# A change to a kernel

A Trainium2 kernel in raw Bass. Each change is traced through the code before it is run; then its result is given, and at the end why.

## The inputs

From the reference program:

~~~python
D_MODEL = 1024
BATCH = 1
SEQ = 2048
DEPTH = 1
CHUNK = 64
N_MEM = 256
ROPE_THETA = 10000.0
EPS = 1e-6
NEG = -1e30
SWA_HEADS = 8
SWA_KV_HEADS = 2
SWA_GROUP = SWA_HEADS // SWA_KV_HEADS
SWA_HEAD_DIM = 64
SWA_WINDOW = 128
SWA_WIN_CHUNKS = SWA_WINDOW // CHUNK
MLA_HEADS = 4
MLA_Q_RANK = 192
MLA_KV_RANK = 128
MLA_NOPE_DIM = 64
MLA_ROPE_DIM = 32
MLA_QK_DIM = MLA_NOPE_DIM + MLA_ROPE_DIM
MLA_V_DIM = 64
MLA_QBLOCK = 128
MEM_HEADS = 4
MEM_HEAD_DIM = 64
COL_SWA_Q = SWA_HEADS * SWA_HEAD_DIM
COL_SWA_K = SWA_KV_HEADS * SWA_HEAD_DIM
COL_SWA_V = SWA_KV_HEADS * SWA_HEAD_DIM
COL_MLA_Q = MLA_Q_RANK
COL_MLA_KV = MLA_KV_RANK
COL_MLA_KR = MLA_ROPE_DIM
COL_MEM_Q = MEM_HEADS * MEM_HEAD_DIM
COL_SIZES = (COL_SWA_Q, COL_SWA_K, COL_SWA_V, COL_MLA_Q, COL_MLA_KV, COL_MLA_KR, COL_MEM_Q)
D_IN = sum(COL_SIZES)
SPLIT_POINTS = tuple(int(v) for v in np.cumsum(COL_SIZES)[:-1])
D_FF = 4 * D_MODEL
kernel_name = "hybrid_swa_mla_memxattn_block"
def setup_inputs(seed: int = 0) -> dict:
    key = jax.random.key(seed)
    ks = jax.random.split(key, 24)
    f32 = jnp.float32
    def w(k, shape, fan_in):
        return jax.random.normal(k, shape, f32) * (fan_in ** -0.5)
    def gain(k, shape):
        return 1.0 + 0.02 * jax.random.normal(k, shape, f32)
    L = DEPTH
    return {
        "x": jax.random.normal(ks[0], (BATCH, SEQ, D_MODEL), f32),
        "mem": jax.random.normal(ks[1], (BATCH, N_MEM, D_MODEL), f32),
        "g_attn": gain(ks[2], (L, D_MODEL)),
        "w_in": w(ks[3], (L, D_MODEL, D_IN), D_MODEL),
        "swa_q_norm": gain(ks[4], (L, SWA_HEAD_DIM)),
        "swa_k_norm": gain(ks[5], (L, SWA_HEAD_DIM)),
        "swa_sinks": 0.5 * jax.random.normal(ks[6], (L, SWA_HEADS), f32),
        "mla_q_a_norm": gain(ks[7], (L, MLA_Q_RANK)),
        "mla_w_uq": w(ks[8], (L, MLA_Q_RANK, MLA_HEADS * MLA_QK_DIM), MLA_Q_RANK),
        "mla_kv_a_norm": gain(ks[9], (L, MLA_KV_RANK)),
        "mla_w_ukv": w(ks[10], (L, MLA_KV_RANK, MLA_HEADS * (MLA_NOPE_DIM + MLA_V_DIM)), MLA_KV_RANK),
        "mla_q_norm": gain(ks[11], (L, MLA_QK_DIM)),
        "mla_k_norm": gain(ks[12], (L, MLA_QK_DIM)),
        "mem_norm": gain(ks[13], (L, D_MODEL)),
        "mem_w_kv": w(ks[14], (L, D_MODEL, 2 * MEM_HEADS * MEM_HEAD_DIM), D_MODEL),
        "mem_q_norm": gain(ks[15], (L, MEM_HEAD_DIM)),
        "mem_k_norm": gain(ks[16], (L, MEM_HEAD_DIM)),
        "w_o": w(ks[17], (L, MIX_WIDTH, D_MODEL), MIX_WIDTH),
        "g_ffn": gain(ks[18], (L, D_MODEL)),
        "w_ff1": w(ks[19], (L, D_MODEL, D_FF), D_MODEL),
        "w_ff2": w(ks[20], (L, D_FF, D_MODEL), D_FF),
    }
def setup_inputs(seed=0):
    import zlib
    import numpy as np
    out = dict(_drawn_inputs(seed))
    spreads = {}
    factors = {'g_attn': 8.0,
     'swa_q_norm': 8.0,
     'swa_k_norm': 8.0,
     'swa_sinks': 8.0,
     'mla_q_a_norm': 8.0,
     'mla_kv_a_norm': 8.0,
     'mla_q_norm': 8.0,
     'mla_k_norm': 8.0,
     'mem_norm': 8.0,
     'mem_q_norm': 8.0,
     'mem_k_norm': 8.0,
     'g_ffn': 9.482}
    for name, (base, spread) in spreads.items():
        noise = np.random.default_rng([zlib.crc32(name.encode()), seed]).standard_normal(out[name].shape)
        drawn = base * np.exp(spread * noise) if base else spread * noise
        out[name] = __import__('jax').numpy.asarray(drawn.astype(out[name].dtype))
    for name, factor in factors.items():
        out[name] = (out[name] * factor).astype(out[name].dtype)
    return out
~~~

## The kernel

This version passes the check below. Parts that the changes do not touch are left out, as marked.

~~~python
from contextlib import ExitStack
import numpy as np
import concourse.bass as bass
from concourse import mybir
ALU = mybir.AluOpType
ACT = mybir.ActivationFunctionType
AX = mybir.AxisListType
F32 = mybir.dt.float32
F32R = mybir.dt.float32r
P = 128
SEQ, DM, FF = 2048, 1024, 4096
NMEM = 256
# ... lines 13 to 16 left out
THETA = 10000.0
# ... lines 18 to 36 left out
def rope_table():
    parts = []
    for d in (SD, LR):
        inv = (1.0 / (THETA ** (np.arange(0, d, 2, dtype=np.float32) / np.float32(d)))).astype(np.float32)
# ... lines 41 to 43 left out
    return np.ascontiguousarray(np.concatenate(parts, axis=1))
# ... lines 45 to 54 left out
def wait(eng, sem, value, alone=True):
    if not isinstance(value, int) or value > 0:
        eng.wait_ge(sem, value)
    if alone and not isinstance(value, int) and eng.engine in ALONE:
        eng.sem_inc(ALONE[eng.engine], 1)
class Chain:
    def __init__(self, eng, sem, n, per_tile):
        self.eng, self.sem, self.n, self.per, self.k = eng, sem, n, per_tile, 0
# ... lines 63 to 70 left out
    def end(self):
# ... lines 72 to 77 left out
def products(pe, out, parts, st=None, first=True, last=True):
# ... lines 79 to 91 left out
UQ = 512
# ... lines 93 to 96 left out
def rings(nc, ctx, base):
    R = dict(at=base)
    def sb(name, shape):
        R[name] = nc.alloc_sbuf_tensor_at(f"a_{name}", shape, F32R, offset=R["at"])
        R["at"] += 4 * int(np.prod(shape[1:]))
# ... lines 102 to 107 left out
    for name, n in (("kp", KP), ("k", KR), ("v", VR), ("q", RQ), ("ql", RL)):
        R[name + "_loaded"] = [ctx.enter_context(nc.semaphore(f"a_{name}_loaded{b}")) for b in range(n)]
    R["front_m_stored"], R["front_lv_stored"] = (ctx.enter_context(nc.semaphore(f"p_{n}_stored")) for n in ("m", "lv"))
    for n in ("l", "mo"):
        R[f"front_{n}_stored"] = [ctx.enter_context(nc.semaphore(f"p_{n}_stored{b}")) for b in range(2)]
    R["k_filled"] = ctx.enter_context(nc.semaphore("a_k_filled"))
# ... lines 114 to 134 left out
def first_loads(sp, R, S, ns):
    for n in ns:
# ... lines 137 to 141 left out
        sp.dma_start(R["q_hi"][0:D + 1 if x == "mem" else D, n, :].bitcast(F32), queries(S, x, h)[:, 0:UQ]).then_inc(R["q_loaded"][n], 16)
        if n < RL:
            sp.dma_start(R["q_lo"][0:2 * D if x == "mem" else D, n, :].bitcast(F32), queries_low(S, x, h)[:, 0:UQ]).then_inc(R["ql_loaded"][n], 16)
# ... lines 145 to 151 left out
def early_visits(nc, ctx, A, S, R, x_at):
    def at(name, shape, off, dt=F32):
        return nc.alloc_sbuf_tensor_at(f"e_{name}", shape, dt, offset=off)
    sems = []
    def sem(name):
        sems.append(nc.alloc_semaphore(f"e_{name}"))
        return sems[-1]
    KB, HC = 1024, DM // 2
# ... lines 160 to 193 left out
    def split_w_lo(eng, k, done):
        eng.wait_ge(w_hi_done, k + 1)
        eng.tensor_tensor(w_lo[:, k, :], raw[k][:, :], w_hi[:, k, :].bitcast(F32), ALU.subtract).then_inc(done, 1)
# ... lines 197 to 201 left out
    def split_m_lo(eng, v, done):
        eng.wait_ge(m_hi_done, v + 1)
        eng.tensor_tensor(m_lo[v % 2][:, :, :], swa[v % 2][:, :, :], m_hi[v % 2][:, :, :].bitcast(F32), ALU.subtract).then_inc(done, 1)
# ... lines 205 to 228 left out
    def add(dve, bank, v, a):
        dve.wait_ge(y_made, 2 * v + a + 1)
        dve.wait_ge(x_loaded[v], 16)
        part = x2[v][:, a * HC:(a + 1) * HC]
        dve.tensor_tensor(part, bank, part, ALU.add).then_inc(added, 1)
    def all_stored(eng):
        eng.wait_ge(stored, 16 * NE)
    return dict(w_hi=w_hi, w_lo=w_lo, load_raw=load_raw, load_swa=load_swa, load_x=load_x, store=store, split_w_hi=split_w_hi,
# ... lines 237 to 239 left out
                all_stored=all_stored, store_last=store_last, sems=sems, end=m_at)
def opening(nc, c, sb, sem, ident, A, S, W, x, x_loaded, at, xT_hi1, xT_lo1, banks):
# ... lines 242 to 245 left out
    KB = 1024
# ... lines 247 to 270 left out
    v_hi_done, ones_made, v_lo_done = sem("mem_v_hi_done"), sem("mem_ones_made"), sem("mem_v_lo_done")
# ... lines 272 to 290 left out
    def sync_stores(sp):
# ... lines 292 to 297 left out
        sp.wait_ge(ones_made, 3)
# ... lines 299 to 303 left out
    def gpsimd_means(pool):
        for b in range(NMT):
            pool.wait_ge(squared, b + 1)
            pool.tensor_scalar(stat[b][:, 0:1], stat[b][:, 0:1], 1.0 / DM, EPS, ALU.mult, ALU.add).then_inc(averaged, 1)
            pool.wait_ge(averaged, b + 1)
            pool.tensor_tensor(stat[b][:, 0:1], stat[b][:, 0:1], half[:, 0:1], ALU.pow).then_inc(rms, 1)
        for b in range(NMT):
            pool.wait_ge(k_summed, b + 1)
            pool.tensor_scalar(stat[b][:, 4:8], stat[b][:, 4:8], 1.0 / MD, EPS, ALU.mult, ALU.add).then_inc(k_averaged, 1)
            pool.wait_ge(k_averaged, b + 1)
            pool.tensor_tensor(stat[b][:, 4:8], stat[b][:, 4:8], half[:, 0:4], ALU.pow).then_inc(k_rms, 1)
    def scalar(ac):
# ... lines 316 to 319 left out
        for k in range(KD):
            ac.wait_ge(w_loaded[k // (KD // 2)], 16)
            ac.activation(w_hi[:, k, :], w_raw[:, k, :], ACT.Copy, scale=g_mem[:, k:k + 1]).then_inc(w_hi_done, 1)
    def scalar_weights(ac, x_squared):
        ac.wait_ge(x_squared, 1)
        ac.wait_ge(g_col_loaded, 16)
        for k in range(KD):
            ac.wait_ge(in_loaded[k], 16)
            ac.activation(W["in_hi"][:, k, :], in_raw[:, k, :], ACT.Copy, scale=g_col[:, k:k + 1]).then_inc(in_hi_done, 1)
# ... lines 329 to 333 left out
        for b in range(NMT):
            ac.wait_ge(made, b + 1)
            ac.wait_ge(rms, NMT)
            ac.activation(kv[:, b, :], pM[b], ACT.Copy, scale=stat[b][:, 0:1]).then_inc(kept, 1)
# ... lines 338 to 345 left out
    def vector(dve):
        for b in range(NMT):
            dve.wait_ge(mT_hi_done, b + 1)
            dve.tensor_tensor(mT_lo[b][:, :, :], pT[b], mT_hi[b][:, :, :].bitcast(F32), ALU.subtract).then_inc(mT_lo_done, 1)
        for k in range(KD):
            dve.wait_ge(w_hi_done, k + 1)
            dve.scalar_tensor_tensor(out=w_lo[:, k, :], in0=w_raw[:, k, :], scalar=g_mem[:, k:k + 1],
                                     in1=w_hi[:, k, :].bitcast(F32), op0=ALU.mult, op1=ALU.subtract).then_inc(w_lo_done, 1)
    def vector_weights(dve):
        for k in range(KD):
            dve.wait_ge(in_hi_done, k + 1)
            dve.scalar_tensor_tensor(out=W["in_lo"][:, k, :], in0=in_raw[:, k, :], scalar=g_col[:, k:k + 1],
                                     in1=W["in_hi"][:, k, :].bitcast(F32), op0=ALU.mult, op1=ALU.subtract).then_inc(in_lo_done, 1)
        dve.wait_ge(k_gain_loaded, 32)
        dve.tensor_tensor(k_gain[:, 0, :], k_gain[:, 0, :], k_gain[:, 1, :], ALU.mult).then_inc(gain_made, 1)
# ... lines 361 to 364 left out
        for e in range(2):
            dve.memset(v_out[:, :, :, e, MD:].bitcast(F32), 1.0 - e).then_inc(ones_made, 1)
        dve.memset(k_lo[MD:MD + 1, :, :].bitcast(F32), 1.0).then_inc(ones_made, 1)
        dve.wait_ge(ones_made, 2)
        dve.tensor_tensor(v_out[:, :, :, 1, 0:MD], kv[:, :, MH * MD:].rearrange("p b (h d) -> p h b d", d=MD),
                          v_out[:, :, :, 0, 0:MD].bitcast(F32), ALU.subtract).then_inc(v_lo_done, 1)
        for b in range(NMT):
            dve.wait_ge(k_rms, b + 1)
            dve.tensor_tensor(kn[b][:, :, :], kv[:, b, 0:MH * MD].rearrange("p (h d) -> p h d", d=MD),
                              over_width(stat[b][:, 4:8], MD), ALU.mult).then_inc(k_scaled, 1)
        dve.wait_ge(gain_made, 1)
        for b in range(NMT):
            dve.wait_ge(k_scaled, b + 1)
            dve.tensor_tensor(kn[b][:, :, :], kn[b][:, :, :], over_heads(k_gain[:, 0, :], MH), ALU.mult).then_inc(k_normed, 1)
    def vector_keys(dve):
        for b in range(NMT):
            dve.wait_ge(k_hi_done, b + 1)
            dve.tensor_tensor(k_lo[0:MD, :, b * P:(b + 1) * P], pK[b], k_hi[:, :, b * P:(b + 1) * P].bitcast(F32), ALU.subtract).then_inc(k_lo_done, 1)
# ... lines 383 to 415 left out
def front(nc, ctx, ident, A, S, W, R, X, E):
# ... lines 417 to 425 left out
    with ExitStack() as c:
        def sb(name, shape, dt=F32):
            return c.enter_context(nc.sbuf_tensor("p_" + name, shape, dt))
        def ps(name, shape):
            return c.enter_context(nc.psum_tensor("p_" + name, shape, F32))
        def sem(name):
            sems.append(nc.alloc_semaphore("p_" + name))
            return sems[-1]
# ... lines 434 to 513 left out
        const_made, first_tops = sem("const_made"), sem("first_tops")
# ... lines 515 to 549 left out
        with nc.Block() as block:
# ... lines 551 to 662 left out
            def _(pool):
# ... lines 664 to 702 left out
                def split_values(t):
                    wait(pool, l_dve, (t.n - 1) * L_DVE)
                    pool.tensor_scalar(kr[:, t.b, :], proj[:, C_KR:C_MQ], 1.0, 1.0, ALU.mult, ALU.mult).then_inc(kr_kept, 1)
# ... lines 706 to 716 left out
                def scale_probs(t):
                    wait(pool, w_dve, (t.n + 1) * W_DVE)
                    pool.tensor_tensor(prob[:, :, 0:KEYS], prob[:, :, 0:KEYS], over_width(sums[:, :], KEYS), ALU.mult).then_inc(scaled, 1)
                def value_lows(t):
                    wait(pool, lv_hi_done, t.n + 1)
                    wait(pool, l_act, t.n * L_ACT + 3)
                    pool.tensor_tensor(lv[:, :, 1, 0:LV], lkv[:, :, LN:], lv[:, :, 0, 0:LV].bitcast(F32), ALU.subtract).then_inc(lv_lo_done, 1)
# ... lines 724 to 756 left out
                def body(i, s):
# ... lines 758 to 764 left out
                    if live(t, NT):
                        wait(pool, x_squared, t.n + 1)
                        pool.tensor_scalar(stat_x[t.b][:, 1:2], stat_x[t.b][:, 0:1], 1.0 / DM, EPS, ALU.mult, ALU.add).then_inc(x_rms, 1)
# ... lines 768 to 779 left out
            def _(ac):
                ac.preload_act_table(ACT.Exp)
                O["scalar"](ac)
                def prepare():
                    O["scalar_keys"](ac)
                    wait(ac, sink_loaded, 16)
                    for n in range(2):
                        for e in range(2):
                            half = slice(e * CHUNK, (e + 1) * CHUNK)
                            ac.activation(sink[half, n * HP:(n + 1) * HP], sink_raw[half, :].rearrange("p (k e) -> p k e", e=2)[:, :, e],
                                          ACT.Copy, scale=1.0 / SCALE).then_inc(sink_made, 1)
                    wait(ac, up_loaded, 16 * 3)
                    wait(ac, g_up_loaded, 16 * 3)
                    for k, (r, w) in enumerate(UP):
                        ac.activation(up_his[k][0:r, :], up_raw[k][0:r, :], ACT.Copy, scale=g_up[0:r, k:k + 1]).then_inc(up_hi, 1)
# ... lines 795 to 828 left out
                def scale_latents(t, turn):
# ... lines 830 to 832 left out
                    st.add(ac.activation(lat[:, 0:2, :].rearrange("p a q -> p (a q)")[:, 0:LQR], proj[:, C_QA:C_KVA], ACT.Copy,
                                         scale=stat[:, 14:15]))
# ... lines 835 to 846 left out
                def exponent(t):
                    wait(ac, w_dve, t.n * W_DVE + 4)
                    ac.activation(prob[:, :, 0:KEYS + 1], prob[:, :, 0:KEYS + 1], ACT.Exp, scale=SCALE).then_inc(exp_done, 1)
# ... lines 850 to 991 left out
            def _(dve):
                O["vector"](dve)
                def prepare():
# ... lines 995 to 997 left out
                    for k, (r, w) in enumerate(UP):
                        wait(dve, up_hi, k + 1)
                        dve.scalar_tensor_tensor(out=up_los[k][0:r, :], in0=up_raw[k][0:r, :], scalar=g_up[0:r, k:k + 1],
                                                 in1=up_his[k][0:r, :].bitcast(F32), op0=ALU.mult, op1=ALU.subtract).then_inc(up_lo, 1)
# ... lines 1002 to 1027 left out
                def prob_low(t):
                    wait(dve, p_hi_done, t.n + 1)
                    dve.tensor_tensor(p_lo[:, :, :], pD[:, :].rearrange("p (n q) -> p n q", n=2), p_hi[:, :, :].bitcast(F32),
                                      ALU.subtract).then_inc(p_lo_done, 1)
# ... lines 1032 to 1093 left out
                def latent_low(t, j, src, hi, lo):
                    wait(dve, l_hi_done, t.n * 2 + 1 + j)
                    dve.tensor_tensor(lo[j][:, :, :], src[:, 0:LC * P].rearrange("p (c q) -> p c q", q=P),
                                      hi[j][:, :, :].bitcast(F32), ALU.subtract).then_inc(l_lo_done, 1)
                def mem_low(t, src):
                    wait(dve, m_hi_done, t.n + 1)
                    dve.tensor_tensor(m_lo[:, :, :], src.rearrange("p (k q) -> p k q", q=P), m_hi[:, :, :].bitcast(F32),
                                      ALU.subtract).then_inc(m_lo_done, 1)
# ... lines 1102 to 1162 left out
                def body(i, s):
# ... lines 1164 to 1197 left out
                    if live(t, NT):
                        wait(dve, x_hi_done, t.n + 1)
                        dve.tensor_tensor(xT_lo[t.b][:, :, :], pG[:, :].rearrange("p (k q) -> p k q", q=P),
                                          xT_hi[t.b][:, :, :].bitcast(F32), ALU.subtract).then_inc(x_lo_done, 1)
# ... lines 1202 to 1217 left out
            def _(pe):
# ... lines 1219 to 1241 left out
                def score(t, before=None):
                    wait(pe, h_dve, (t.n + 1) * H_DVE)
                    wait(pe, h_act, (t.n + 1) * H_ACT)
                    for b in range(NB8):
                        n, hp = b // HP, b % HP
                        g = hp * 2 // SG
                        pick = slice(0, 3, 2) if n == 0 else slice(0, 2)
# ... lines 1249 to 1253 left out
                        pe.matmul(out, q, k_hi[t.b][:, g, pick, :], start=True, stop=False)
                        if mixes:
                            weigh_part(before, 2 * (b - ALONE_FIRST))
                        ins = pe.matmul(out, q, k_lo[t.b][:, g, pick, :], start=False, stop=True)
# ... lines 1258 to 1409 left out
    def last_stores(sp):
        rows, b = slice((NT - 1) * P, NT * P), (NT - 1) % 2
        for j, dst in enumerate((S["q_mla"], S["k_mla"])):
            for e, part in enumerate((last_hi, last_lo)):
                sp.dma_start(dst[e].rearrange("c p t -> p c t")[:, :, rows], part[j][:, :, :].bitcast(F32)).then_inc(l_stored[j], 16)
# ... lines 1415 to 1420 left out
KH = KD // 2
# ... lines 1422 to 1435 left out
def mlp(nc, ctx, F, A, S, out, bank):
# ... lines 1437 to 1440 left out
    def at(name, shape, off, dt=F32):
        return nc.alloc_sbuf_tensor_at(f"f_{name}", shape, dt, offset=base + off)
    def sem(name):
        return ctx.enter_context(nc.semaphore(f"f_{name}"))
    KB = 1024
# ... lines 1446 to 1538 left out
    def sum_w1(pool, u, half):
        raw, sums = w1_raw[u.par], w1_sum[u.par]
        a11_, a12_, a21_, a22_ = raw[:, 0, 0:KH, :], raw[:, 0, KH:, :], raw[:, 1, 0:KH, :], raw[:, 1, KH:, :]
        if half == 0:
# ... lines 1543 to 1546 left out
            pool.tensor_tensor(sums[:, 1, :, :], sums[:, 0, :, :], a11_, ALU.subtract).then_inc(w_summed, 1)
            return
        pool.tensor_tensor(a21_, a11_, a21_, ALU.subtract).then_inc(w_summed, 1)
        wait(pool, w_summed, 4 * u.n + 2)
        pool.tensor_tensor(sums[:, 2, :, :], a12_, sums[:, 1, :, :], ALU.subtract).then_inc(w_summed, 1)
# ... lines 1552 to 1563 left out
    def split_w1_lo(dve, u, j):
        wait(dve, w_hi_done, split_count(u, j))
        dve.tensor_tensor(w1_lo[j][:, :, :], left(u, j), w1_hi[j][:, :, :].bitcast(F32), ALU.subtract).then_inc(w_lo_done, 1)
# ... lines 1567 to 1658 left out
    def gpsimd(pool):
        def sum_a(u):
# ... lines 1661 to 1667 left out
            pool.tensor_tensor(s2[b][:, :], s1[b][:, :], a11[b][:, :], ALU.subtract).then_inc(a_summed, 1)
            pool.tensor_tensor(a21[b][:, :], a11[b][:, :], a21[b][:, :], ALU.subtract).then_inc(a_summed, 1)
            wait(pool, a_summed, 4 * u.n + 2)
            wait(pool, a12_made, u.n + 1)
            pool.tensor_tensor(s4[b][:, :], a12[b][:, :], s2[b][:, :], ALU.subtract).then_inc(a_summed, 1)
        def right_sums(n):
            b11 = tmp[n % 2][:, :]
            wait(pool, r_loaded[n % 2], 64 * (n // 2 + 1))
            pool.tensor_tensor(r3[n][:, :], r3[n][:, :], r1[n][:, :], ALU.subtract).then_inc(r3_made, 1)
            wait(pool, r3_made, n + 1)
            pool.tensor_tensor(r1[n][:, :], r1[n][:, :], b11, ALU.subtract).then_inc(r1_made, 1)
# ... lines 1679 to 1681 left out
            pool.tensor_tensor(r4[n][:, :], r4[n][:, :], b11, ALU.subtract).then_inc(r4_made, 1)
# ... lines 1683 to 1779 left out
    def vector(dve):
        def split_t(p, j):
            wait(dve, t_hi_done, NOPS * p + j + 1)
            dve.tensor_tensor(t_lo[j][:, :, :], t_raw[j][:, :, :], t_hi[j][:, :, :].bitcast(F32), ALU.subtract).then_inc(t_lo_done, 1)
        def square(a, u, read, done):
            wait(dve, read, u.n + 1)
            x = a[u.par][:, :]
            dve.scalar_tensor_tensor(out=x, in0=x, scalar=0.0, in1=x, op0=ALU.max, op1=ALU.mult).then_inc(done, 1)
        def split_step(s):
# ... lines 1789 to 1793 left out
            dve.tensor_tensor(w2_lo[w][:, :], right_raw(s), w2_hi[w][:, :].bitcast(F32), ALU.subtract).then_inc(w2_lo_done, 1)
            wait(dve, a_hi_done, s + 1)
            dve.tensor_tensor(a_lo[a][:, :], a_raw[a][:, :], a_hi[a][:, :].bitcast(F32), ALU.subtract).then_inc(a_lo_done, 1)
# ... lines 1797 to 1900 left out
    def tensor(pe):
        def body(at):
            u, v = at(0), at(1)
            for j in (P6, P5, P2, P7):
                if is_unit(u, 0):
                    if j < 4:
                        continue
# ... lines 1908 to 1916 left out
        for q in range(NOPS):
            for g in range(KT // 2):
# ... lines 1919 to 1921 left out
                for b in range(8):
# ... lines 1923 to 1928 left out
                    ins = products(pe, banks2[b][:, :], [(a_hi[x % AR][:, tok], a_lo[x % AR][:, tok], w2_hi[x % WRG][:, :], w2_lo[x % WRG][:, :])
                                                         for x in (s, s + 1)], first=g == 0, last=g == KT // 2 - 1)
# ... lines 1931 to 1936 left out
def attend_and_project(nc, ctx, ident, F, A, S, R, E, banks, M):
    NU = SEQ // UQ
    VD = 64
    LAG, GAP = 4, 4
    LOWEST = -3.0e38
    R32, RP, RS = 4, 5, 2
    HC = DM // 2
    RX, RW = 4, 3
    TB = 32
    def cols(u):
        return slice(u * UQ, (u + 1) * UQ)
    heads = []
    for h in range(MH):
        heads.append(dict(D=MD, causal=False, x="mem", v="v_mem", h=h, out=(2 + h // 2, h % 2)))
        heads.append(dict(D=LD, causal=True, x="mla", v="v", h=h, out=(h // 2, h % 2)))
    units, steps, chunks, pieces = [], [], [], []
    for u in range(NU):
        for hd in heads:
            n = QT * (u + 1) if hd["causal"] else NMEM // P
            U = len(units)
            units.append(dict(hd=hd, u=u, start=len(steps), n=n, chunks=[], piece=len(pieces)))
            for k in range(n):
                d0 = k * P - u * UQ if hd["causal"] else -1
                steps.append((U, k, min(max(d0, 0), UQ - 256), d0))
            number = u + 1 if hd["causal"] else 1
            for j in range(number):
                pieces.append((U, j, CW if hd["causal"] else NMEM))
            for ch in range(number):
                for q in range(QT):
                    keys = (QT * u + q + 1) * P if hd["causal"] else NMEM
                    units[-1]["chunks"].append(len(chunks))
                    chunks.append((U, q, ch, min(CW, keys - ch * CW)))
    N, NUNITS = len(steps), len(units)
# ... lines 1970 to 1978 left out
    at = {}
    def put(name, slot, x):
        at.setdefault(name, {}).setdefault(slot, []).append(x)
    def of(name, slot):
        return at.get(name, {}).get(slot, [])
    latest, chunk_slot = 1e9, {}
    for n in reversed(range(len(chunks))):
        U = chunks[n][0]
# ... lines 1987 to 1990 left out
        U = chunks[n][0]
        put("chunk", chunk_slot[n], n)
        assert U < RQ or chunk_slot[n] > end_of(U - RQ) - 1
    scale_slot = []
    for U, x in enumerate(units):
        first, last = chunk_slot[x["chunks"][0]], chunk_slot[x["chunks"][-1]]
        put("turn", last + 2, U)
        if U >= RQ:
            put("q_load", max(first - 7, end_of(U - RQ)), U)
        if U >= RL:
            put("ql_load", max(x["start"] - 9, end_of(U - RL)), U)
        end = end_of(U) + LAG
        put("stage", end, U)
        if U % 4 == 3:
# ... lines 2005 to 2014 stand in the diff
        if n >= KR:
            put("k_load", max(piece_first[n] - 9, piece_last[n - KR] + 1), n)
        if n >= VR:
            put("v_load", max(piece_first[n] + LAG - 9, piece_last[n - VR] + LAG + 1), n)
    ready = [scale_slot[8 * (u + 1) - 1] + 4 for u in range(NU)]
# ... lines 2020 to 2023 left out
    for u in range(NU + 1):
        local = [(t, 0) for t in LOCAL_OF[u]]
        other = [(t, 1) for t in range(QT * u - QT, QT * u)] if u else []
        if u == NU:
            first = ready[u - 1]
            for i, x in enumerate(other):
                visits.append(x)
                portion_slot += [first + 4 * i + 2 * a for a in range(2) for _ in range(KH)]
            continue
        lo, n = first_slot[u] if u else RAMP, 2 * (len(local) + len(other))
        hi = first_slot[u + 1]
        for i in range(0, n, 2):
# ... lines 2036 to 2039 left out
            visits.append(take.pop(0))
# ... lines 2041 to 2061 left out
    for v, (t, part) in enumerate(visits):
        first, half, last = (portion_slot[v * 2 * KH + i] for i in (0, KH - 1, 2 * KH - 1))
# ... lines 2064 to 2068 left out
        if part == 0:
# ... lines 2070 to 2075 left out
        put("added", last + later, (v, 1))
        last += later
        store_slot.append(last + 2)
        put("x2_store", last + 2, v)
        if part and v >= NV - QT:
# ... lines 2081 to 2084 left out
            put("h_store", last + 7, t)
            if t % 2:
                for half in range(2):
                    put("t_sum", tail + 18 if t == NT - 3 and half else last + 7, (t, half))
        elif part:
            put("square", last + 1, t)
            put("norm", last + 2, t)
            turn = last + 4
            while of("spread", turn) or of("spread", turn + 1):
# ... lines 2094 to 2096 left out
            put("h_store", last + 7, t)
            if t % 2:
                for half in range(2):
                    put("t_sum", last + 7, (t, half))
    for j in range(len(F["t_hi"])):
        put("t_load", N + LAG + 2, j)
    put("w1_load", scale_slot[-1] + 2, 0)
    put("w1_load", tail + 8, 1)
    for j, (high, lows) in enumerate(((-5, (-1, 3)), (-3, (7, 10)), (-1, (13, 14)), (17, (15, 15)))):
        put("t_high", tail + high, j)
        for part, s in enumerate(lows):
            put("t_low", tail + s, (j, part))
# ... lines 2109 to 2128 left out
    KB = 1024
    room = dict(at=R["at"] - F["base"])
    def sb(name, shape, dt=F32, at=None):
        if at is None:
            at = room["at"]
            room["at"] += -(-int(np.prod(shape[1:])) // 8) * 32
        return nc.alloc_sbuf_tensor_at(f"a_{name}", shape, dt, offset=F["base"] + at)
    def sem(name):
        return ctx.enter_context(nc.semaphore(f"a_{name}"))
    kp_hi, k_hi, k_lo, vals, q_hi, q_lo = (R[x] for x in ("kp_hi", "k_hi", "k_lo", "vals", "q_hi", "q_lo"))
    first_rows, last_rows = 124 * KB, 156 * KB
    prob = [sb(f"prob{b}", [P, UQ], at=first_rows + 2 * KB * b) for b in range(R32)]
# ... lines 2141 to 2148 stand in the diff
    zeros = sb("zeros", [P, P])
    assert room["at"] <= 80 * KB
    mixed = [sb(f"mixed{b}", [P, QT, UQ], at=(80 + 12 * b) * KB) for b in range(2)]
    swa = [sb(f"swa{b}", [P, KH, P], at=(88 + 2 * b) * KB) for b in range(2)]
# ... lines 2153 to 2164 left out
    pA, pS, pO = banks[0:2], banks[2:4], banks[4:6]
    pX, pY = banks[6][:, :].rearrange("p (k q) -> p k q", q=P), banks[7]
    const_made = sem("const_made")
    k_filled = R["k_filled"]
    kp_loaded, k_loaded, v_loaded, q_loaded, ql_loaded = (R[x + "_loaded"] for x in ("kp", "k", "v", "q", "ql"))
    scored, max_done = sem("scored"), sem("max_done")
    reduced, neg_done, row_turned, row_done = sem("reduced"), sem("neg_done"), sem("row_turned"), sem("row_done")
# ... lines 2172 to 2177 stand in the diff
    x_loaded = [sem(f"x_loaded{b}") for b in range(RX)]
    m_hi_done, m_lo_done = sem("m_hi_done"), sem("m_lo_done")
    y_made, added, squared, rms, normed = sem("y_made"), sem("added"), sem("squared"), sem("rms"), sem("normed")
    turned, kept, summed = sem("turned"), sem("kept"), sem("summed")
# ... lines 2182 to 2191 left out
    def y_bank(v, a):
        if v < NV - QT:
            return pY
        return [(pA[0], pA[1]), (pY, pS[0]), (pO[0], pS[1]), (pY, pS[0])][v - NV + QT][a]
    LAST = NUNITS // 4 - 1
    def spread_bank(g, i):
        return pO[1][:, :] if i and g == NUNITS // 4 - 1 else pX[:, :, :].rearrange("p a q -> p (a q)")
    def turned_bank(t, e):
        return pO[1][:, :].rearrange("p (k q) -> p k q", q=P) if e and t >= NT - QT else pX
# ... lines 2201 to 2203 left out
    def sync(sp):
        rest = min(min(at[x]) for x in ("kp_load", "q_load", "ql_load", "k_load", "v_load"))
        for s in slots:
# ... lines 2207 to 2247 left out
            for v in of("x_load", s):
                t, part = visits[v]
                wait(sp, x2_stored[v % RX], 16 * (v // RX))
                wait(sp, normed, sum(x[1] for x in visits[:max(v - RX + 1, 0)]))
                if part:
# ... lines 2253 to 2264 left out
            for v in of("x2_store", s):
                t, part = visits[v]
                sp.wait_ge(added, 2 * v + 2)
                sp.dma_start(S["x2" if part else "x_local"][t * P:(t + 1) * P, :], x2[v % RX][:, :]).then_inc(x2_stored[v % RX], 16)
# ... lines 2269 to 2286 left out
            for n in of("w1_load", s):
                if n == 0:
                    sp.wait_ge(scaled, NUNITS // 2)
# ... lines 2290 to 2298 left out
    def gpsimd(pool):
        pool.memset(neg_max[:, :, :], 0.0).then_inc(const_made, 1)
        pool.wait_ge(const_made, 1)
        pool.memset(part_max[0:CHUNK, :, 0:1], LOWEST).then_inc(const_made, 1)
        pool.wait_ge(const_made, 2)
        pool.memset(zeros[:, :], 0.0).then_inc(const_made, 1)
        pool.wait_ge(const_made, 3)
        pool.memset(half_[:, :], -0.5).then_inc(const_made, 1)
        pool.wait_ge(const_made, 4)
        for b in range(2):
            pool.memset(srow[b][:, :], 1.0).then_inc(const_made, 1)
            pool.wait_ge(const_made, 5 + b)
        pool.memset(pick[:, :, :], 0.0).then_inc(const_made, 1)
        pool.wait_ge(const_made, 7)
# ... lines 2313 to 2318 stand in the diff
                pool.wait_ge(exp_done, s + 1)
                hi_wait(pool, s)
                wait(pool, pv_done, s + 1 - RP)
                pool.tensor_tensor(p_lo[s % RP][:, c0:], prob[s % R32][:, c0:], p_hi[s % RP][:, c0:].bitcast(F32),
                                   ALU.subtract).then_inc(lo_done, 1)
            for t in of("square", s):
                pool.wait_ge(squared, t + 1)
                wait(pool, rms, 2 * t)
                pool.tensor_scalar(stat[:, 1:2], stat[:, 0:1], 1.0 / DM, EPS, ALU.mult, ALU.add).then_inc(rms, 1)
# ... lines 2328 to 2330 left out
            for t, half in of("t_sum", s):
                own, prev, done = hT[1], hT[0], t // 2 * 4
                if half == 0:
# ... lines 2334 to 2337 left out
                    pool.tensor_tensor(tsum[:, 0, :, :], own[:, KH:, :], own[:, 0:KH, :], ALU.subtract).then_inc(summed, 1)
                    wait(pool, summed, done + 1)
                    pool.tensor_tensor(own[:, 0:KH, :], own[:, 0:KH, :], prev[:, 0:KH, :], ALU.subtract).then_inc(summed, 1)
                else:
                    pool.tensor_tensor(tsum[:, 1, :, :], tsum[:, 0, :, :], prev[:, 0:KH, :], ALU.add).then_inc(summed, 1)
                    wait(pool, summed, done + 3)
                    pool.tensor_tensor(tsum[:, 2, :, :], prev[:, KH:, :], tsum[:, 1, :, :], ALU.subtract).then_inc(summed, 1)
# ... lines 2345 to 2350 left out
                    pool.wait_ge(y_made, 2 * NV)
                M["sum_w1"](pool, unit_at(0, 0, n), half)
    def scalar(ac):
        ac.preload_act_table(ACT.Exp)
        for s in slots:
            if 0 <= s < N:
                U, k, c0, d0 = steps[s]
                if s == 0:
                    ac.wait_ge(const_made, 11)
                scale = float(units[U]["hd"]["D"]) ** -0.5
                dst, src = prob[s % R32], pS[s % RS]
                ac.wait_ge(qk_done, s + 1)
                hi_wait(ac, s - R32)
                wait(ac, lo_done, s + 1 - R32)
                if d0 >= 0:
                    if c0 < d0:
                        ac.activation(dst[:, c0:d0], zeros[:, 0:d0 - c0], ACT.Copy)
                    ac.activation(dst[CHUNK:, d0:d0 + CHUNK], zeros[CHUNK:, 0:CHUNK], ACT.Copy)
                    ac.activation(dst[0:CHUNK, d0:], src[0:CHUNK, d0:], ACT.Exp, scale=scale)
                    ac.activation(dst[CHUNK:, d0 + CHUNK:], src[CHUNK:, d0 + CHUNK:], ACT.Exp, scale=scale).then_inc(exp_done, 1)
                else:
                    ac.activation(dst[:, :], src[:, :], ACT.Exp, scale=scale).then_inc(exp_done, 1)
                if on_act[s]:
                    wait(ac, pv_done, s + 1 - RP)
                    ac.activation(p_hi[s % RP][:, :], src[:, :], ACT.Exp, scale=scale).then_inc(hi_act, 1)
# ... lines 2376 to 2382 left out
                ins.then_inc(row_done, 1)
            for U in of("stage", s):
                wait(ac, pv_done, end_of(U))
                tile, half = units[U]["hd"]["out"]
                u, g, r = units[U]["u"], U // 4, U % 4
                if u >= 2:
                    ac.wait_ge(m_lo_done, visit_of[QT * (u - 1) - 1, 1] + 1)
# ... lines 2390 to 2395 stand in the diff
            for v, ks in of("m_split", s):
                t, part = visits[v]
                wait(ac, y_made, 2 * (v - 1) if v not in EARLY[1:] else 2 * EARLY[0])
                if part:
# ... lines 2400 to 2416 left out
            for t in of("norm", s):
                ac.wait_ge(squared, t + 1)
                ac.wait_ge(rms, 2 * t + 2)
                ac.activation(xn[:, :], x2[visit_of[t, 1] % RX][:, :], ACT.Copy, scale=stat[:, 2:3]).then_inc(normed, 1)
# ... lines 2421 to 2430 left out
    def vector(dve):
# ... lines 2432 to 2442 left out
        def negate(U):
            last = units[U]["chunks"][-1]
            dve.wait_ge(max_done, last + 1)
# ... lines 2446 to 2448 left out
            dve.tensor_reduce(neg_max[:, :, 0], part_max[:, :, 0 if units[U]["hd"]["causal"] else 1:chunks[last][2] + 2], AX.X, ALU.max, negate=True
# ... lines 2450 to 2453 left out
        def cast(r):
# ... lines 2455 to 2457 left out
            dve.tensor_copy(p_hi[r % RP][:, c0:], prob[r % R32][:, c0:]).then_inc(hi_dve, 1)
        def scale(g, i):
            part = mixed[g // 2 % 2][:, (2 if i == 0 else 0) + g % 2, :]
            dve.wait_ge(spread, 2 * g + i + 1)
            dve.tensor_tensor(part, part, spread_bank(g, i), ALU.mult).then_inc(scaled, 1)
        def split_wo(k):
            dve.wait_ge(w_hi_done, k + 1)
            dve.tensor_tensor(w_lo[:, k, :], wo_raw[k % RW][:, :], w_hi[:, k, :].bitcast(F32), ALU.subtract).then_inc(w_lo_done, 1)
        def split_m(v, ks):
            t, part = visits[v]
            raw = some(mixed[t // QT % 2], ks)[:, :, t % QT * P:(t % QT + 1) * P] if part else swa[t % 2][:, :, :]
            dve.wait_ge(m_hi_done, split_count(v, ks[0]))
            dve.tensor_tensor(some(m_lo[m_of(v)], ks), raw, some(m_hi[m_of(v)], ks).bitcast(F32), ALU.subtract).then_inc(m_lo_done, 1)
# ... lines 2471 to 2475 left out
        def take_h(t, e):
# ... lines 2477 to 2484 left out
            dve.tensor_tensor(hT[t % 2][:, e * KH:(e + 1) * KH, :], turned_bank(t, e),
                              over_width(g_col[:, e * KH:(e + 1) * KH], P), ALU.mult).then_inc(kept, 1)
        for s in slots:
# ... lines 2488 to 2493 left out
            for g, i in of("scale", s):
                if g < LAST:
                    scale(g, i)
# ... lines 2497 to 2503 left out
                split_wo(k)
            for v, ks in of("m_split", s - 2):
                if v < NV - QT:
                    split_m(v, ks)
            for g, i in of("invert", s):
# ... lines 2509 to 2514 stand in the diff
            for v, ks in of("m_split", s):
                if v >= NV - QT:
                    split_m(v, ks)
            for v, a in of("added", s):
# ... lines 2519 to 2523 left out
            for j, part in of("t_low", s):
                ks = slice(part * KH // 2, (part + 1) * KH // 2)
                dve.wait_ge(F["t_hi_done"], j + 1)
                ins = dve.tensor_tensor(F["t_lo"][j][:, ks, :], F["t_raw"][j][:, ks, :], F["t_hi"][j][:, ks, :].bitcast(F32), ALU.subtract)
                if part:
# ... lines 2529 to 2531 left out
    def tensor(pe):
# ... lines 2533 to 2541 left out
        for s in slots:
# ... lines 2543 to 2569 left out
            if 0 <= r < N:
                U, k, c0, d0 = steps[r]
                n = piece_at(U, k)
                if k == 0:
                    wait(pe, staged, U - 1)
# ... lines 2575 to 2578 left out
                products(pe, pO[U % 2][0:VW, c0:], [(vt[:, 0, :], vt[:, 1, :], p_hi[r % RP][:, c0:], p_lo[r % RP][:, c0:])],
                         first=(k == 0), last=(r + 1 == end_of(U))).then_inc(pv_done, 1)
            for v, a, k in of("portion", s):
                b, part = m_of(v), visits[v][1]
                high, low = (w_hi, w_lo) if part else (E["w_hi"], E["w_lo"])
                cols_o = slice(a * HC, (a + 1) * HC)
                if k == 0:
                    if (v, a) == (NV - QT, 0):
# ... lines 2587 to 2590 left out
                        pe.wait_ge(staged, NUNITS - 1)
# ... lines 2592 to 2594 left out
                if part and v == visit_of[0, 1]:
                    pe.wait_ge(w_lo_done, k + 1)
                ins = products(pe, y_bank(v, a)[:, :], [(m_hi[b][:, k, :], m_lo[b][:, k, :], high[:, k, cols_o], low[:, k, cols_o])],
                               first=(k == 0), last=(k == KH - 1))
# ... lines 2599 to 2606 left out
            for t, e in of("turn_h", s):
                pe.wait_ge(normed, t + 1)
                wait(pe, kept, 2 * t + (e if t < NT - QT else 0))
                wait(pe, scaled, count_to("spread", s - 1))
                for k in range(KH):
                    ins = pe.transpose(turned_bank(t, e)[:, k, :], xn[:, (e * KH + k) * P:(e * KH + k + 1) * P], ident[:, :])
                ins.then_inc(turned, 1)
            for g, i in of("spread", s):
# ... lines 2615 to 2623 stand in the diff
        eng.wait_ge(normed, NT)
        for b in range(2, RX):
            eng.wait_ge(x2_stored[b], 16 * NV // RX)
    def turned_left(eng):
        eng.wait_ge(t_stored, 64 * NT // 2)
# ... lines 2629 to 2637 left out
def hybrid_block(nc, x, mem, g_attn, w_in, swa_q_norm, swa_k_norm, swa_sinks, mla_q_a_norm, mla_w_uq,
# ... lines 2639 to 2645 left out
    def dram(name, shape, dt=F32):
        return nc.dram_tensor(f"s_{name}", shape, dt, kind="Internal").ap()
# ... lines 2648 to 2655 left out
    with ExitStack() as ctx:
# ... lines 2657 to 2660 left out
        R = rings(nc, ctx, nc.sbuf_base)
# ... lines 2662 to 2668 left out
        with ExitStack() as c:
            base = nc.sbuf_base
            F = dict(base=base,
# ... lines 2672 to 2678 left out
            F["t_loaded"] = [ctx.enter_context(nc.semaphore(f"f_t_loaded{j}")) for j in range(NOPS)]
            F["t_hi_done"], F["t_lo_done"] = (ctx.enter_context(nc.semaphore(f"f_t_{x}_done")) for x in ("hi", "lo"))
            banks = [c.enter_context(nc.psum_tensor(f"bank{b}", [P, 512], F32)) for b in range(8)]
# ... lines 2682 to 2709 left out
def kernel(**inputs):
# ... lines 2711 to 2714 left out
    for name, a in [(n, inputs[n]) for n in INPUTS] + [("rope", rope_table())]:
        a = np.ascontiguousarray(a)
        arrays[f"in_{name}"] = a
        args.append(nc.dram_tensor(f"in_{name}", a.shape, mybir.dt.from_np(a.dtype), kind="ExternalInput").ap())
# ... lines 2719 to 2722 left out
~~~

## The check

Each version is built for the chip and then run in the instruction-level simulator with its race detector on. The run must end, and the outputs must be finite and agree with the reference within bounds. A version can fail by a data race, a semaphore race, a deadlock, NaN or inf, wrong values, a read of memory that it has not written, or a refusal by the build. The simulator fills memory that was never written with NaN and refuses most reads of bytes that still belong to an earlier tile. The race detector takes semaphore waits and drains, with what follows from them, as order. Queue order serves between TensorE's matmuls and transposes, except in the row-tile case below; on another engine it does not order a compute instruction's write after an earlier compute instruction's read, whatever the distance. It also counts as data races, when nothing orders them, two engines on one PSUM bank and 32-partition quadrant, reads included; two matmuls from different row tiles of one tiling mode into one bank and quadrant; and two Pool instructions in which different Q7 cores both read or both write the same 16 partitions, the cores being counted from each operand's start partition. A wait on an engine's compute instruction covers its earlier compute instructions. Most reads of SBUF or PSUM bytes last written under another tensor's name are refused, padding included.

## Change 1, to the kernel above

~~~diff
--- before.py
+++ after.py
@@ -2005,10 +2005,12 @@
             last = U + 1 == NUNITS
             for i in range(4):
                 put("invert", end if last else end + 1 + i, (U // 4, i))
+            if not last:
+                put("parts", end + 5, U // 4)
             for i in range(2):
-                put("spread", end + 1 if last else end + 6 + i, (U // 4, i))
-                put("scale", end + 1 if last else end + 7 + i, (U // 4, i))
-        scale_slot.append(end + 1 if U + 1 == NUNITS else end + 8)
+                put("spread", end + 1 if last else end + 7 + i, (U // 4, i))
+                put("scale", end + 1 if last else end + 8 + i, (U // 4, i))
+        scale_slot.append(end + 1 if U + 1 == NUNITS else end + 9)
     for n in range(len(pieces)):
         if n >= KP:
             put("kp_load", max(chunk_slot[chunk_first[n]] - 8, chunk_slot[chunk_last[n - KP]] + 1), n)
@@ -2141,8 +2143,12 @@
     p_hi = [sb(f"p_hi{b}", [P, UQ], F32R, at=last_rows + 2 * KB * b) for b in range(RP)]
     p_lo = [sb(f"p_lo{b}", [P, UQ], F32R, at=last_rows + 2 * KB * (RP + b) if b < 3 else first_rows + 2 * KB * (3 + b)) for b in range(RP)]
     room["at"] = E["end"] - F["base"]
+    row_lo = [sb(f"row_lo{b}", [P, UQ], F32R, at=room["at"] + 2 * KB * b) for b in range(2)]
     srow = [sb(f"srow{b}", [P, UQ]) for b in range(2)]
+    pick_r = sb("pick_r", [P, 2, P], F32R, at=room["at"])
     pick = sb("pick", [P, 2, P])
+    keep_one = sb("keep_one", [P, 1])
+    row_hi = sb("row_hi", [P, UQ], F32R, at=first_rows + 2 * KB * R32 + 512 * 3)
     part_max = sb("part_max", [P, QT, 1 + SEQ // CW])
     neg_max = sb("neg_max", [P, QT, TB], at=first_rows + 2 * KB * R32)
     neg_row = [sb(f"neg_row{b}", [P, QT, TB], at=first_rows + 2 * KB * R32 + 512 * (1 + b)) for b in range(2)]
@@ -2172,6 +2178,8 @@
     qk_done, exp_done, pv_done = sem("qk_done"), sem("exp_done"), sem("pv_done")
     hi_act, hi_dve, lo_done = sem("hi_act"), sem("hi_dve"), sem("lo_done")
     staged, inverted, spread, scaled = sem("staged"), sem("inverted"), sem("spread"), sem("scaled")
+    row_hi_done, row_lo_done, picks_made = sem("row_hi_done"), sem("row_lo_done"), sem("picks_made")
+    ones_made = sem("ones_made")
     wo_loaded = [sem(f"wo_loaded{b}") for b in range(RW)]
     w_hi_done, w_lo_done, g_loaded = sem("w_hi_done"), sem("w_lo_done"), sem("g_loaded")
     swa_loaded = [sem(f"swa_loaded{b}") for b in range(2)]
@@ -2313,6 +2321,13 @@
         for r in range(4):
             pool.memset(pick[32 * r:32 * r + 1, r % 2, r // 2 * VD:(r // 2 + 1) * VD], 1.0).then_inc(const_made, 1)
         pool.wait_ge(const_made, 11)
+        pool.tensor_scalar(pick_r[:, :, :], pick[:, :, :], 1.0, 1.0, ALU.mult, ALU.mult).then_inc(picks_made, 1)
+        pool.memset(keep_one[:, :], 1.0).then_inc(ones_made, 1)
+        for r in range(4):
+            pool.wait_ge(ones_made, 1 + r)
+            pool.memset(keep_one[32 * r:32 * r + 1, :], 0.0).then_inc(ones_made, 1)
+        pool.wait_ge(picks_made, 1)
+        pool.wait_ge(ones_made, 5)
         for s in slots:
             if 0 <= s < N:
                 c0 = steps[s][2]
@@ -2390,6 +2405,10 @@
                 ac.activation(mixed[u % 2][half * VD:(half + 1) * VD, tile, :], pO[U % 2][0:VD, :], ACT.Copy)
                 wait(ac, spread, 2 * (g - 1))
                 ac.activation(srow[g % 2][32 * r:32 * r + 1, :], pO[U % 2][VD:VD + 1, :], ACT.Copy).then_inc(staged, 1)
+            for g in of("parts", s):
+                ac.wait_ge(inverted, 4 * (g + 1))
+                wait(ac, spread, 2 * g)
+                ac.activation(row_hi[:, :], srow[g % 2][:, :], ACT.Copy).then_inc(row_hi_done, 1)
             for k in of("wo_split", s):
                 ac.wait_ge(wo_loaded[k % RW], 16 * (k // RW + 1))
                 ac.activation(w_hi[:, k, :], wo_raw[k % RW][:, :], ACT.Copy).then_inc(w_hi_done, 1)
@@ -2509,6 +2528,12 @@
                 part = slice(i * P, (i + 1) * P)
                 dve.wait_ge(staged, 4 * (g + 1))
                 dve.reciprocal(srow[g % 2][:, part], srow[g % 2][:, part]).then_inc(inverted, 1)
+            for g in of("parts", s - 1):
+                dve.wait_ge(row_hi_done, g + 1)
+                if g == 0:
+                    dve.wait_ge(ones_made, 5)
+                dve.scalar_tensor_tensor(row_lo[g % 2][:, :], srow[g % 2][:, :], keep_one[:, 0:1], row_hi[:, :].bitcast(F32), ALU.add, ALU.subtract
+                                         ).then_inc(row_lo_done, 1)
             for g, i in of("scale", s):
                 if g == LAST:
                     scale(g, i)
@@ -2615,9 +2640,14 @@
                 pe.wait_ge(inverted, 4 * (g + 1))
                 wait(pe, kept, count_to("turn_h", s))
                 wait(pe, scaled, 2 * g + (i if g < NUNITS // 4 - 1 else 0))
+                if g == LAST:
+                    pe.matmul(spread_bank(g, i), pick[:, i, :], srow[g % 2][:, :], start=True, stop=True).then_inc(spread, 1)
+                    continue
                 if g == 0:
-                    pe.wait_ge(const_made, 11)
-                pe.matmul(spread_bank(g, i), pick[:, i, :], srow[g % 2][:, :], start=True, stop=True).then_inc(spread, 1)
+                    pe.wait_ge(picks_made, 1)
+                pe.wait_ge(row_lo_done, g + 1)
+                pe.matmul(spread_bank(g, i), pick_r[:, i, :], row_hi[:, :], start=True, stop=False)
+                pe.matmul(spread_bank(g, i), pick_r[:, i, :], row_lo[g % 2][:, :], start=False, stop=True).then_inc(spread, 1)
     def portions_made(eng):
         eng.wait_ge(y_made, 2 * NV)
     def rows_left(eng):
~~~

### Trace

1. The hunks in order.
 - Schedule: a "parts" slot at `end + 5` for every group but the last; "spread" moves to `end + 7 + i`, "scale" to `end + 8 + i`, and `scale_slot` to `end + 9`.
 - Buffers: `row_lo[0..1]` and `pick_r` at explicit offsets, `keep_one` [P,1], `row_hi` after the `neg_row` buffers.
 - Semaphores: `row_hi_done`, `row_lo_done`, `picks_made`, `ones_made`.
 - Pool prologue: copies `pick` into `pick_r`, fills `keep_one`, waits for both.
 - ScalarE: `row_hi` from `srow[g % 2]`.
 - VectorE: `row_lo[g % 2]` from `srow`, `keep_one` and `row_hi`.
 - TensorE: LAST keeps the fp32 matmul on `pick` and `srow`; other groups do two F32R matmuls into `spread_bank`; the `const_made` wait is replaced.

2. Schedule, by hand. There are 4 × 8 = 32 units, so 8 groups, and LAST = 7. For group 0 (units of 2, 4, 2, 4 steps) `end_of` is 12, so `end` is 16. Inverts fall at 17 to 20, parts on ScalarE at 21, on VectorE (`of("parts", s - 1)`) at 22, spreads at 23 and 24, scales at 24 and 25. Can this form a cycle? ScalarE waits for `inverted` 4, issued by slot 20; VectorE waits for `row_hi_done` 1, issued at 21; TensorE waits for `row_lo_done` 1, issued at 22. Each wait points to an earlier slot. Group 1 ends about 12 slots later, and its `wait(ac, spread, 2 * g)` wants 2, reached at slot 24, before 33. No cycle appears. Effects of the later `scale_slot` on left-out asserts cannot be seen.

3. Addresses. What do the explicit offsets share? `row_lo[b]` is placed `at=room["at"] + 2 * KB * b`, and `sb` with an explicit `at` does not advance `room["at"]`. The next line, `srow = [sb(f"srow{b}", [P, UQ]) for b in range(2)]`, then takes the same 2 KiB pairs: UQ × 4 = 2048 bytes each. So `row_lo[0]` is exactly the bytes of `srow[0]`, and `row_lo[1]` those of `srow[1]`. In the same way `pick_r` sits on `pick` (1024 bytes). Only `keep_one` adds 32 bytes, so the 80 KiB assert sees small growth. `row_hi`: `neg_max` is 4 × 32 × 4 = 512 bytes and the two `neg_row` follow, so it starts 9.5 KiB after `first_rows` and ends at 11.5 KiB. `p_lo[3]` begins at 2 × (3 + 3) = 12 KiB. No overlap shows among the printed buffers; left-out ones are unknown.

4. Operand rules. `row_lo` comes from `scalar_tensor_tensor` with two SBUF tensors and a [P,1] pointer scalar, all starting at partition 0, so the different-quadrant hazard that the Trainium skill's VectorE page describes does not arise. Both new matmuls have F32R on both sides. The moving width is 512, one bank. The Pool memsets touch SBUF only. All are legal as printed.

5. Pool prologue. `pick_r` reads `pick` after `const_made` 11, in place and element for element. `keep_one` is filled, then each `pool.wait_ge(ones_made, 1 + r)` orders one single-partition memset after the previous one; the total is 5. VectorE waits for 5 at g == 0, TensorE for `picks_made` 1. At LAST the `const_made` wait is gone, but TensorE passed `picks_made` at g == 0, after const 11. The order is closed.

6. Races around the group buffers. Could ScalarE overwrite `row_hi` while group g − 1 still reads it? `wait(ac, spread, 2 * g)` covers both of TensorE's pairs for g − 1, and TensorE had waited for `row_lo_done` g, which covers VectorE's read. For `srow`: staging group g waits `spread` for 2(g − 1), so group g − 2's matmuls on `row_lo[g % 2]` have ended, and VectorE's write precedes them. Within a group, VectorE overwrites `srow[g % 2]` after `row_hi_done`, which follows ScalarE's read. It also follows its own reciprocals, through `inverted` 4 awaited by ScalarE. No unordered pair is found.

7. Values. For the four staged rows `keep_one` is 0, so `row_lo` = srow − row_hi, the low part. For the other 124 rows `srow` is 1.0, `row_hi` is 1.0 and `keep_one` is 1, so `row_lo` = 1 + 1 − 1 = 1.0. `pick_r` is zero on those rows, so they add nothing. The 1.0 is plainly there to leave a harmless number in the shared bytes for the next reciprocal. The accumulation in `spread_bank` is start=True then start=False, back to back on one queue, which the PSUM page of the Trainium skill allows. The numbers hold.

8. Names. Who last wrote the bytes that each read touches? In group 0, `srow[0]` was written whole by the Pool memset, its four rows by staging, and then whole by four reciprocals, all as `srow0`. ScalarE's read and VectorE's in0 read are good. VectorE then writes all 128 partitions × 2 KiB as `row_lo0`. TensorE reads them as `row_lo0`: good. Group 1 does the same on index 1.

9. Group 2 returns to index 0. Staging writes only `srow[g % 2][32 * r:32 * r + 1, :]`, that is, partitions 0, 32, 64 and 96, as `srow0`. Then `dve.reciprocal(srow[g % 2][:, part], srow[g % 2][:, part])` reads all 128 partitions of `srow0`. Partitions 1 to 31, 33 to 63, 65 to 95 and 97 to 127 were last written as `row_lo0` at group 0. Does anything printed rewrite them as `srow0` in between? The memset of `srow` is in the Pool prologue only, and the stage hunk writes one row at a time. Nothing does. The check refuses most reads of bytes last written under another tensor's name, even where the value is right, and so should refuse this one at the first invert of group 2.

10. The same question for `pick`. After the prologue its bytes belong to `pick_r`. At g == LAST, `pe.matmul(spread_bank(g, i), pick[:, i, :], srow[g % 2][:, :], ...)` reads them as `pick`. No later write to `pick` is printed. That is a second refusal of the same kind, later in the run.

11. Weighing. The build, the order of waits, the races and the arithmetic all hold on the printed lines. The aliased names do not: the group 2 reciprocal reads 124 partitions last written as `row_lo0`, on every schedule, and the LAST matmul on `pick` would follow. The forecast is a refused read of bytes that belong to another tensor, met first at `dve.reciprocal` for g = 2.

Verdict before the run: it reads memory that it has not written, or goes out of bounds (chance of passing: 9 in 100).

### Result

The version read memory that it had not written, or went out of bounds.

~~~text
RuntimeError: Attempt to read data for sbuf tensor a_srow0_6743 (id: 284) accessed memory that's potentially conflicting with
  - a_row_lo0_6741 (line 2137, 
~~~

## Trying a fix

Step 9 found this fault: `a_srow0` is read over partitions last written as `a_row_lo0`, and the message names both. Its line 2137 goes with `a_row_lo0`; the text is cut there. A repair must rewrite `srow` whole before restaging. Step 10's `pick` read is mended too.

~~~diff
--- before.py
+++ after.py
@@ -2337,4 +2337,8 @@
                 pool.tensor_tensor(p_lo[s % RP][:, c0:], prob[s % R32][:, c0:], p_hi[s % RP][:, c0:].bitcast(F32),
                                    ALU.subtract).then_inc(lo_done, 1)
+            for g, i in of("scale", s):
+                if i == 1 and g + 2 <= LAST:
+                    pool.wait_ge(spread, 2 * (g + 1))
+                    pool.memset(srow[g % 2][:, :], 1.0).then_inc(picks_made, 1)
             for t in of("square", s):
                 pool.wait_ge(squared, t + 1)
@@ -2405,4 +2409,5 @@
                 ac.activation(mixed[u % 2][half * VD:(half + 1) * VD, tile, :], pO[U % 2][0:VD, :], ACT.Copy)
                 wait(ac, spread, 2 * (g - 1))
+                wait(ac, picks_made, g)
                 ac.activation(srow[g % 2][32 * r:32 * r + 1, :], pO[U % 2][VD:VD + 1, :], ACT.Copy).then_inc(staged, 1)
             for g in of("parts", s):
@@ -2642,5 +2647,5 @@
                 wait(pe, scaled, 2 * g + (i if g < NUNITS // 4 - 1 else 0))
                 if g == LAST:
-                    pe.matmul(spread_bank(g, i), pick[:, i, :], srow[g % 2][:, :], start=True, stop=True).then_inc(spread, 1)
+                    pe.matmul(spread_bank(g, i), pick_r[:, i, :].bitcast(F32), srow[g % 2][:, :], start=True, stop=True).then_inc(spread, 1)
                     continue
                 if g == 0:
~~~

Six resets, for groups 0 to 5, return each shared row buffer to `srow` after both spreads. With the prologue's one, `picks_made` reaches g before group g is staged. Group 0 resets at slot 25 and group 2 stages from 30, so no cycle shows. LAST reads 0 and 1 through `pick_r`. No bytes or semaphores are added. What remains is a fault in left-out lines that the first refusal hid. Chance of passing: 82 in 100.

The patched version passed the check.

The run confirms that the rewritten `srow` and the LAST read through `pick_r` pass together; they were not run on a chip. The patch removes the refused read, but it only quiets the check: the memset puts 1.0 where 124 rows already hold 1.0, staging overwrites the other four rows, and `pick_r` holds the same 0 and 1 as `pick`, so the results are the same. It costs six Pool memsets and makes ScalarE's staging wait for Pool, and `keep_one` is no longer needed. The cause's "A repair must rewrite `srow` whole" is too strong: separate bytes for `row_lo` would also serve, if room exists.

## Why change 1 failed

The deciding rule comes from the check: most reads of bytes last written under another tensor's name are refused, even where the value is right. Before the change no printed buffer shared the bytes of `srow`, so the prologue memset kept the unstaged partitions valid for every later reciprocal. By the code a chip would not be harmed: `keep_one` leaves exactly 1.0 in the 124 rows and staging replaces the other four.

The trace in hindsight. The forecast was right. Step 9 decided it, resting on the shared addresses found in step 3. Recounted: 32 units give 8 groups, group 0 ends at slot 16, `row_hi` spans 9.5 to 11.5 KiB after `first_rows`, and 128 − 4 leaves 124 partitions. The second fault, in step 10, was not reached by the failing run; the patched version still overlays `pick_r` on `pick` but reads `pick_r[:, i, :].bitcast(F32)` at LAST, so it lacks that fault. The later `scale_slot` in step 2 did not stop the build.

To carry over. When two names share bytes, follow each name round its buffer cycle: before a read under one name, check that every byte it reads which the other name wrote has since been rewritten under the name that is read, and not only the rows whose values change. Correct numbers in the untouched rows do not satisfy this checker.
